# A change to a kernel

A Trainium2 kernel in Tile. Each change is traced through the code before it is run; then its result is given, and at the end why.

## The inputs

From the reference program:

~~~python
D_MODEL = 1024
BATCH = 1
SEQ = 256
DEPTH = 2
CHUNK = 64
D_MIX = D_MODEL
POOL_WINDOWS = (2, 4, 8, 16)
N_POOL_GROUPS = len(POOL_WINDOWS)
D_POOL = D_MIX // 4
POOL_GC = D_POOL // N_POOL_GROUPS
D_SGU = D_MIX // 2
SGU_HEADS = 4
SGU_HD = D_SGU // SGU_HEADS
SGU_BLOCK = 128
D_CONV = D_MIX - D_POOL - D_SGU
CONV_W = 3
D_IN = D_POOL + 2 * D_SGU + 3 * D_CONV
SPLITS = (D_POOL, D_POOL + D_SGU, D_POOL + 2 * D_SGU, D_POOL + 2 * D_SGU + D_CONV, D_POOL + 2 * D_SGU + 2 * D_CONV)
D_FF = (7 * D_MODEL) // 2
N_EXPERTS = 8
TOP_K = 2
N_DENSE = (DEPTH + 1) // 2
N_MOE = DEPTH // 2
EPS = 1e-6
Q_BLOCK = 128
D_MIX_2 = D_MODEL
N_HEADS = 8
QK_NOPE = 64
QK_ROPE = 32
QK_DIM = QK_NOPE + QK_ROPE
V_DIM = 64
Q_LORA = 384
KV_LORA = 256
ATTN_W = N_HEADS * V_DIM
CONV_W_2 = D_MIX_2 - ATTN_W
CONV_K = 31
D_FF_2 = 2816
ROPE_THETA = 10000.0
IN_COLS = Q_LORA + KV_LORA + QK_ROPE + 2 * CONV_W_2
_drawn_inputs = setup_inputs
def setup_inputs(seed=0):
    out = dict(first_inputs(seed))
    for name, value in second_inputs(seed + 1).items():
        if name != "x":
            out[name + "_2"] = value
    return out
def setup_inputs(seed=0):
    import zlib
    import numpy as np
    out = dict(_drawn_inputs(seed))
    spreads = {}
    factors = {'sgu_ln_b': 2.846,
     'router_b': 3.614,
     'ffn1_norm_2': 4.349,
     'mix_norm_2': 4.208,
     'q_latent_norm_2': 8.0,
     'kv_latent_norm_2': 8.0,
     'q_norm_2': 8.0,
     'k_norm_2': 8.0,
     'conv_ln_g_2': 4.111,
     'conv_ln_b_2': 4.411,
     'ffn2_norm_2': 5.109}
    for name, (base, spread) in spreads.items():
        noise = np.random.default_rng([zlib.crc32(name.encode()), seed]).standard_normal(out[name].shape)
        drawn = base * np.exp(spread * noise) if base else spread * noise
        out[name] = __import__('jax').numpy.asarray(drawn.astype(out[name].dtype))
    for name, factor in factors.items():
        out[name] = (out[name] * factor).astype(out[name].dtype)
    return out
~~~

## The kernel

This version passes the check below. Parts that the changes do not touch are left out, as marked.

~~~python
from collections import deque
from contextlib import ExitStack, nullcontext
import numpy as np
import concourse.bass as bass
import concourse.tile as tile
from concourse import mybir
from concourse._compat import with_exitstack
F32 = mybir.dt.float32
F32R = mybir.dt.float32r
BF16 = mybir.dt.bfloat16
AF = mybir.ActivationFunctionType
ALU = mybir.AluOpType
AX = mybir.AxisListType
PSUM = bass.MemoryType.PSUM
D = 1024
EPS = 1e-6
T = 256
NE = 8
F1 = 3584
F2 = 2816
HEADS = 8
QK = 96
TAPS = 31
SPLIT = 26
UNIT = 2048
RAW = 4
SLOTS = 96
GROUPS = SLOTS // 32
HL = 3
MORE = 2
LAG = 1
STAGES = ("mix0", "ffn0", "mix1", "moe", "f1_0", "mla0", "f2_0", "f1_1", "mla1", "f2_1")
def blocks_of(f):
    return [(f0, min(512, f - f0)) for f0 in range(0, f, 512)]
def moe_order():
    return [(e, b) for e in range(NE) for b in range(F1 // 512)]
# ... lines 37 to 57 left out
    before = np.broadcast_to(np.tril(np.ones((NE, NE), np.float32), -1).reshape(1, -1), (128, 64))
# ... lines 59 to 64 left out
    def add(key, ws, r0, rn, c0, cn, woven=1):
        ws = ws if isinstance(ws, list) else [ws]
        k = rn // 128 if woven > 1 else len(ws) * rn // 128
        plan.append((key, here[0], here[1], k, cn * len(ws) if woven > 1 else cn, [(*w, r0, rn, c0, cn) for w in ws], woven))
        here[1] += 1
    def cols(key, w, c0, cn, rows, cut):
        for i, r0 in enumerate(range(0, rows, cut)):
            add((key, i), w, r0, min(cut, rows - r0), c0, cn)
    def plan_ffn(key, gate, up, down, f):
        bl = blocks_of(f)
        def dn(b):
            for i in range(bl[b][1] // 256):
                add(((key, "d", b), i), down, bl[b][0] + i * 256, 256, 0, D)
        for b, (f0, w) in enumerate(bl):
            cols((key, "gu", b), [gate, up], f0, w, D, 128 * 1024 // w)
            if b:
                dn(b - 1)
        dn(len(bl) - 1)
    def plan_moe():
        seq = moe_order()
        def dn(e, b):
            for i in range(2):
                add(((("moe", e), "d", b), i), ("moe_w_down", (0, e)), b * 512 + i * 256, 256, 0, D)
        for i, (e, b) in enumerate(seq):
            for j in range(4):
                add(((("moe", e), "gu", b), j), [("moe_w_gate", (0, e)), ("moe_w_up", (0, e))], j * 256, 256, b * 512, 512, 4)
            if i >= LAG:
                dn(*seq[i - LAG])
        for s in seq[-LAG:]:
            dn(*s)
    def plan_mix(l):
        w = ("w_in", (l,))
        cols(("v", l), w, 768, 512, D, 512)
        cols(("a", l), w, 0, 256, D, D)
        cols(("gx", l), w, 1536, 512, D, 512)
        cols(("gb", l), w, 1280, 256, D, D)
        cols(("u", l), w, 256, 512, D, 512)
        for i, r in enumerate((0, 768, 256, 512)):
            add((("wo", l), i), ("w_out", (l,)), r, 256, 0, D)
    def plan_mla(l):
        w = ("w_in_2", (l,))
        cols(("ca", l), w, 672, 512, D, 512)
        cols(("cg", l), w, 1184, 512, D, 512)
        cols(("cq", l), w, 0, 384, D, 512)
        cols(("ck", l), w, 384, 288, D, 512)
        for i in range(2):
            add((("uq", l), i), ("w_uq_2", (l,)), 0, 384, 384 * i, 384)
        add((("ukv", l), 0), ("w_ukv_2", (l,)), 0, 256, 0, D)
        for i in range(4):
            add((("wo2", l), i), ("w_out_2", (l,)), 256 * i, 256, 0, D)
# ... lines 115 to 143 left out
class Stream:
    def __init__(self, tc, raw, hl, plan, arrays):
        self.last = None
        self.arrays = arrays
        self.tc, self.nc, self.raw, self.hl, self.plan = tc, tc.nc, raw, hl, plan
        self.loaded = self.cut = self.taken = 0
        self.tiles, self.parts = {}, {}
        self.free = deque((self.whole, len(plan)) for _ in range(RAW))
    def whole(self, pool=None, tag="raw", bufs=RAW):
        t = (pool or self.raw).tile([128, UNIT], F32, tag=tag, name="raw", bufs=bufs)
        return [t]
    def source(self, i):
        _, stage, u, k, n, *_ = self.plan[i]
        return self.arrays[f"w_{stage}"][u * 128:(u + 1) * 128, :k * n]
    def after(self):
        last = self.last
        here = last is not None and any(i is last for i in self.nc.cur_bb.bb.instructions)
        return self.tc.issue_after(last) if here else nullcontext()
# ... lines 162 to 177 left out
    def extend(self, places):
        self.free.extend(places)
        self.load()
    def ahead(self, upto):
        while self.cut < min(upto + 1, len(self.plan)) and self.plan[self.cut][1] != "moe":
# ... lines 183 to 186 left out
            h = self.hl.tile([128, UNIT], F32R, tag="wh", name="wh")
            l = self.hl.tile([128, UNIT], F32R, tag="wl", name="wl")
# ... lines 189 to 198 left out
    def hold(self, key):
        i = self.taken
        assert self.plan[i][0] == key and i == self.cut, (self.plan[i][0], key)
        self.load(i + 1)
        ts, place = self.tiles.pop(i)
        w = UNIT // len(ts)
        self.cut += 1
        self.taken += 1
        def cols(k, c, n):
            at = k * D + c
            return ts[at // w][:, at % w:at % w + n]
        return cols, place
    def give(self, units):
        for _, place in units:
            self.free.append(place)
        self.load()
    def take(self, key, more=2):
        i = self.taken
        assert self.plan[i][0] == key, (self.plan[i][0], key)
        self.ahead(i + more)
        self.taken += 1
        return self.parts.pop(i)
@with_exitstack
def model(ctx, tc, A, out, stages=STAGES):
    nc = tc.nc
    X_IN = A["x"]
    const = ctx.enter_context(tc.tile_pool(name="const", bufs=1))
    raw = ctx.enter_context(tc.tile_pool(name="raw", bufs=RAW))
    hlp = ctx.enter_context(tc.tile_pool(name="hl", bufs=HL))
    xp = ctx.enter_context(tc.tile_pool(name="xt", bufs=4))
    sm = ctx.enter_context(tc.tile_pool(name="small", bufs=6))
    tp = ctx.enter_context(tc.tile_pool(name="tmp", bufs=2))
    mm = ctx.enter_context(tc.tile_pool(name="mm", bufs=4, space=PSUM))
    acc = ctx.enter_context(tc.tile_pool(name="acc", bufs=4, space=PSUM))
    plan, ends = weight_plan(stages)
    moe_end = ends.get("moe")
    W = Stream(tc, raw, hlp, plan, A)
    X = [const.tile([128, D], F32, name=f"X{t}") for t in range(2)]
    c0 = const.tile([128, 512], F32, name="c0")
    nc.sync.dma_start(X[0], X_IN[0, 0:128, :])
    ident, tri, iota = (c0[:, i * 128:(i + 1) * 128] for i in range(3))
    before = c0[:, 384:448]
    cossin = c0[:, 448:512].rearrange("p (t c) -> p t c", t=2)
    mhalf = const.tile([128, 8], F32, name="mhalf")
    nc.gpsimd.memset(mhalf, -0.5)
    nc.scalar.activation(sm.tile([128, 8], F32, tag="s8", name="s8", bufs=8), mhalf, AF.Square)
    gcol = {"both": (const.tile([128, 16], F32, name="both"), 0, 8)}
    def load_rows(names, pool, tag, e, bufs=1):
        n = sum(k for _, k in names)
        p = pool.tile([128, 512], F32, tag=tag, name="rows", bufs=bufs)[:, :128]
        g = const.tile([128, n], F32, name="g_" + names[0][0])
# ... lines 250 to 255 left out
        def turn():
            ps = mm.tile([128, 512], F32, tag="mm", name="ps")
            nc.tensor.transpose(ps[:, :n], p[:n], ident[:n, :n])
            nc.vector.tensor_copy(g, ps[:, :n])
# ... lines 260 to 266 left out
    def gain(nm, l):
        g, r, n = gcol[nm]
        return g[:, r + l * n:r + (l + 1) * n]
    qkg = const.tile([QK, 4], F32, name="qkg")
    cw = const.tile([128, 2, 4, TAPS], F32, name="cw")
    def parameters(pool):
# ... lines 273 to 278 left out
        p = pool.tile([128, 512], F32, tag="rows2", name="rows")[:, :128]
        e.dma_start(p[0:2, :QK], A["q_norm_2"])
        e.dma_start(p[2:4, :QK], A["k_norm_2"])
        c = pool.tile([128, 512], F32, tag="rows3", name="taps")[:2 * TAPS]
        e.dma_start(c, A["conv_w_2"].rearrange("l k c -> (l k) c"))
        def turn():
# ... lines 285 to 288 left out
            ps = mm.tile([128, 512], F32, tag="mm", name="ps")
# ... lines 290 to 292 left out
            ps = mm.tile([128, 512], F32, tag="mm", name="ps")
# ... lines 294 to 297 left out
    if stages[0] != "mix0":
        with tc.tile_pool(name="rows", bufs=1) as pool:
            parameters(pool)()
    def bank(tag="mm"):
        p = mm if tag == "mm" else acc
        return p.tile([128, 512], F32, tag=tag, name=tag)
    def small(w=1):
        return sm.tile([128, w], F32, tag=f"s{w}", name=f"s{w}", bufs={1: 12, 8: 8}.get(w, 4))
    def rstd_of(ms, w=1):
        r = small(w)
        nc.gpsimd.tensor_scalar(r, ms, EPS, None, ALU.add)
        nc.gpsimd.tensor_tensor(r, r, mhalf[:, :w], op=ALU.pow)
        return r
    def mean_square(src, w, scale=None):
        ms = small()
        junk = tp.tile([128, D], F32, tag="junk", name="junk", bufs=1)
        nc.scalar.activation(junk[:, :w], src, AF.Square, scale=float(w) ** -0.5 if scale is None else scale, accum_out=ms)
        return ms
    def mul(outs, sh, sl, ks, part, first, last):
        h, l = part
        n = len(ks)
        for i, k in enumerate(ks):
            for o, (a, b), *r in outs:
                j = i + (r[0] if r else 0)
                nc.tensor.matmul(o, sh[:, k, :], h[:, j, a:b], start=first and i == 0, stop=False)
                nc.tensor.matmul(o, sh[:, k, :], l[:, j, a:b], start=False, stop=False)
            for o, (a, b), *r in outs:
                nc.tensor.matmul(o, sl[:, k, :], h[:, i + (r[0] if r else 0), a:b], start=False, stop=last and i == n - 1)
    def turn4(srcs, tag="mm"):
        ps = bank(tag)
        for j, s in enumerate(srcs):
            nc.tensor.transpose(ps[:, j * 128:(j + 1) * 128], s, ident)
        return ps[:, :len(srcs) * 128].rearrange("p (c t) -> p c t", t=128)
    def cut2(oh, ol, ps, g=None):
        n = ps.shape[1]
        src = ps
        if g is not None:
            src = tp.tile([128, 4, 128], F32, tag="t32", name="t32")[:, :n]
            nc.vector.tensor_tensor(src, ps, g.unsqueeze(2).to_broadcast([128, n, 128]), op=ALU.mult)
        nc.scalar.activation(oh, src, AF.Copy)
        nc.vector.tensor_tensor(ol, src, oh.bitcast(F32), op=ALU.subtract)
    def xt():
        x = xp.tile([128, 2, 8, 128], F32R, tag="x", name="xhl")
        return [x[:, 0], x[:, 1]]
    def quarters(dt, shape=(4, 128)):
        a = tp.tile([128, 2, 2, *shape], dt, tag="ghl", name="ghl")
        return [[a[:, i, t] for t in range(2)] for i in range(2)]
    class Norm:
        def __init__(self, g, post=None):
            self.g, self.post = g, post
            self.h, self.l, self.r = {}, {}, {}
        def turn(self, t):
            self.h[t], self.l[t] = xt()
            for j in range(2):
                ps = turn4([X[t][:, (4 * j + i) * 128:(4 * j + i + 1) * 128] for i in range(4)])
                cut2(self.h[t][:, 4 * j:4 * j + 4], self.l[t][:, 4 * j:4 * j + 4], ps, self.g()[:, 4 * j:4 * j + 4])
            r = rstd_of(mean_square(X[t], D))
            if self.post is not None:
                nc.vector.scalar_tensor_tensor(X[t], X[t], r, self.post, ALU.mult, ALU.mult)
                q = rstd_of(mean_square(X[t], D))
                nc.gpsimd.tensor_tensor(r, r, q, op=ALU.mult)
            self.r[t] = r
    class Last:
        def __init__(self, post=None):
            self.post = post
        def turn(self, t):
            cs = [slice(j * 512, (j + 1) * 512) for j in range(2)]
            if self.post is not None:
                a, b = (mean_square(X[t][:, c], 512, D ** -0.5) for c in cs)
                r = small()
                nc.gpsimd.tensor_scalar(r, a, b, EPS, ALU.add, ALU.add)
                nc.gpsimd.tensor_tensor(r, r, mhalf[:, :1], op=ALU.pow)
            for c, e in zip(cs, (nc.sync, nc.scalar)):
                if self.post is not None:
                    nc.vector.scalar_tensor_tensor(X[t][:, c], X[t][:, c], r, self.post[:, c], ALU.mult, ALU.mult)
                e.dma_start(out[0, t * 128:(t + 1) * 128, c], X[t][:, c])
    def residual(t, y, f=None):
        for j in range(2):
            xs = X[t][:, j * 512:(j + 1) * 512]
            if f is None:
                nc.vector.tensor_tensor(xs, y[t][j], xs, op=ALU.add)
            else:
                nc.vector.scalar_tensor_tensor(xs, y[t][j], f, xs, ALU.mult, ALU.add)
    def halves(y, t):
        return [(y[t][j], (j * 512, (j + 1) * 512)) for j in range(2)]
    def finish(keys, y, sh, sl, ks, nout, f=None, first=False):
        u = W.take(keys[0], 1)
        v = W.take(keys[1], 0)
        mul(halves(y, 0), sh[0], sl[0], ks[0], u, first, False)
        mul(halves(y, 0), sh[0], sl[0], ks[1], v, False, True)
        residual(0, y, f)
        mul(halves(y, 1), sh[1], sl[1], ks[0], u, first, False)
        nout.turn(0)
        W.ahead(W.taken + 1)
        for o in [[o] for o in halves(y, 1)] if isinstance(nout, Last) else [halves(y, 1)]:
            mul(o, sh[1], sl[1], ks[1], v, False, True)
        residual(1, y, f)
    def begin(keys, nin, n):
        ps = [bank(), bank()]
        u = W.take(keys[0], 1)
        v = W.take(keys[1], 0)
        for t in range(2):
            mul([(ps[t][:, :n], (0, n))], nin.h[t], nin.l[t], range(4), u, True, False)
            if t == 0:
                nin.turn(1)
                W.ahead(W.taken)
                mul([(ps[0][:, :n], (0, n))], nin.h[0], nin.l[0], range(4, 8), v, False, True)
        mul([(ps[1][:, :n], (0, n))], nin.h[1], nin.l[1], range(4, 8), v, False, True)
        return ps
    def project(key, parts, nin, n, kmap, tag="mm"):
        ps = [bank(tag), bank(tag)]
        for i in range(parts):
            u = W.take((key, i))
            for t in range(2):
                mul([(ps[t][:, :n], (0, n))], nin.h[t], nin.l[t], kmap[i], u, i == 0, i == parts - 1)
        return ps
    K2 = [range(0, 4), range(4, 8)]
    K1 = [range(0, 8)]
    def ffn(key, f, nin, nout, half=None):
        bl = blocks_of(f)
        nb = len(bl)
        y, gh, gl, g32 = [], {}, {}, {}
        def gate_up(b, between=lambda: None):
# ... lines 421 to 423 left out
            def part(t, i, u):
                if t not in ps:
                    ps[t] = [bank(), bank()]
                mul([(p[:, :w], (0, w), j * n) for j, p in enumerate(ps[t])], nin.h[t], nin.l[t], range(i * n, (i + 1) * n), u, i == 0, (i + 1) * n == 8)
# ... lines 428 to 444 left out
            g32[b] = [tp.tile([128, 512], F32, tag="g32", name="g32", bufs=4) for _ in range(2)]
# ... lines 446 to 449 left out
        def turn_g(b, tag="mm"):
            w = bl[b][1] // 128
            g = g32.pop(b)
            gh[b], gl[b] = quarters(F32R)
            for t in range(2):
                ps = turn4([g[t][:, i * 128:(i + 1) * 128] for i in range(w)], tag)
                cut2(gh[b][t][:, :w], gl[b][t][:, :w], ps)
        def down(b, i):
            if not y:
                y.extend([bank("acc") for _ in range(2)] for _ in range(2))
            u = W.take(((key, "d", b), i))
            for t in range(2):
                mul(halves(y, t), gh[b][t], gl[b][t], range(2 * i, 2 * i + 2), u, b == 0 and i == 0, False)
        for b in range(nb):
            gate_up(b, (lambda: turn_g(0, "acc")) if b == 1 else lambda: None)
            if b:
                down(b - 1, 0)
                turn_g(b)
                if b < nb - 1:
                    down(b - 1, 1)
        if bl[-1][1] == 512:
            down(nb - 2, 1)
            finish([((key, "d", nb - 1), i) for i in range(2)], y, gh[nb - 1], gl[nb - 1], [range(0, 2), range(2, 4)], nout, half)
        else:
            cat = [[Two(a[b1][t], a[b2][t]) for t in range(2)] for a in (gh, gl) for b1, b2 in [(nb - 2, nb - 1)]]
            finish([((key, "d", nb - 2), 1), ((key, "d", nb - 1), 0)], y, cat[0], cat[1], [range(2, 4), range(4, 6)], nout, half)
    class Two:
        def __init__(self, a, b):
            self.a, self.b = a, b
        def __getitem__(self, i):
            p, k, c = i
            return self.a[p, k, c] if k < 4 else self.b[p, k - 4, c]
    def mixer1_const(l, pool):
        c = {}
        c["c1"] = pool.tile([128, 2048], F32, name="c1")
        nc.sync.dma_start(c["c1"], A["cst1"])
        for nm, key, w in (("lg", "sgu_ln_g", 512), ("lb", "sgu_ln_b", 512), ("ps", "pool_scale", 256)):
            c[nm] = pool.tile([128, w], F32, name=nm)
            nc.sync.dma_start(c[nm], A[key][l][None, :].to_broadcast([128, w]))
        c["cw"] = pool.tile([128, 3, 256], F32, name="cw1")
        for k in range(3):
            nc.sync.dma_start(c["cw"][:, k], A["conv_w"][l, k][None, :].to_broadcast([128, 256]))
        c["pw"] = pool.tile([128, 2, 128], F32, name="pw")
# ... lines 493 to 496 left out
        c["bs"] = pool.tile([4, 128], F32, name="bs")
        nc.sync.dma_start(c["bs"], A["sgu_b"][l])
        c["ws"] = pool.tile([128, 4, 128], F32, name="ws")
        nc.sync.dma_start(c["ws"], A["sgu_w"][l].rearrange("h i j -> i h j"))
        return c
    def mixer1(l, nin, nout, c, pool):
# ... lines 503 to 505 left out
        def group(t, src, w, k0):
            r = rstd_of(mean_square(src, w))
            n = w // 128
            s = tp.tile([128, 512], F32, tag="gn", name="gn")
            nc.vector.tensor_scalar(s[:, :w], src, r, None, ALU.mult)
            return lambda: cut2(yh[t][:, k0:k0 + n], yl[t][:, k0:k0 + n],
                                turn4([s[:, i * 128:(i + 1) * 128] for i in range(n)]), gain("group_g", l)[:, k0:k0 + n])
        ps_v = begin([(("v", l), i) for i in range(2)], nin, 512)
        vn = []
        for t in range(2):
            v = tp.tile([128, 512], F32, tag="g32", name="vn", bufs=4)
# ... lines 517 to 543 left out
        wsT = pool.tile([128, 4, 128], F32, name="wsT")
# ... lines 545 to 547 left out
        bsT = pool.tile([128, 4], F32, name="bsT")
# ... lines 549 to 588 left out
        for t in range(2):
# ... lines 590 to 592 left out
            m = tp.tile([128, 512], F32, tag="g32", name="mixed", bufs=4)
# ... lines 594 to 618 left out
    def mla_const(l, pool):
        c = {}
        c["rg"] = pool.tile([128, 2, 32], F32, name="rg")
        for i, nm in enumerate(("q_norm_2", "k_norm_2")):
            nc.sync.dma_start(c["rg"][:, i], A[nm][l, 64:96][None, :].to_broadcast([128, 32]))
        c["neg"] = pool.tile([1, 64], BF16, name="neg")
        nc.gpsimd.memset(c["neg"], -1e30)
        c["low"] = pool.tile([1, 128], BF16, name="low")
        nc.gpsimd.memset(c["low"][:, 0:64], 1.0)
        nc.gpsimd.memset(c["low"][:, 64:128], 0.0)
        c["rot"] = pool.tile([128, 2, 2, 4, 16], F32, name="rot")
# ... lines 630 to 635 left out
        c["uT"] = pool.tile([128, 4, T + TAPS - 1], F32, name="uT")
        nc.gpsimd.memset(c["uT"][:, :, 0:TAPS - 1], 0.0)
        return c
    def rope(dst, src, rot, n):
        a, b = src[:, :, 0:16], src[:, :, 16:32]
        w = [rot[:, j].unsqueeze(1).to_broadcast([128, n, 16]) for j in range(4)]
        t1, t2, t3 = (tp.tile([128, 8, 16], F32, tag=f"rp{i}", name=f"rp{i}", bufs=1)[:, :n] for i in range(3))
        e = nc.gpsimd
        e.tensor_tensor(t1, a, w[0], op=ALU.mult)
        e.tensor_tensor(t2, b, w[1], op=ALU.mult)
        e.tensor_tensor(t3, a, w[2], op=ALU.mult)
        e.tensor_tensor(dst[:, :, 0:16], t1, t2, op=ALU.subtract)
        e.tensor_tensor(t1, b, w[3], op=ALU.mult)
        e.tensor_tensor(dst[:, :, 16:32], t3, t1, op=ALU.add)
    def mla(l, nin, nout, c, pool):
# ... lines 651 to 654 left out
        for t in range(2):
            b = tp.tile([128, 512], F32, tag="g32", name="ug", bufs=4)
# ... lines 657 to 659 left out
        cv = [pool.tile([128, T], F32, name=f"cv{i}") for i in range(4)]
        def tap(i, k):
            src = uT[:, i, k:k + T]
            w = cw[:, l, i, k:k + 1]
            if k == 0:
                nc.vector.tensor_scalar(cv[i], src, w, gain("conv_b_2", l)[:, i:i + 1], ALU.mult, ALU.add)
            else:
                nc.vector.scalar_tensor_tensor(cv[i], src, w, cv[i], ALU.mult, ALU.add)
        def pe_conv(i, k0):
            ps = bank("acc")
            for k in range(k0, TAPS):
                d = pool.tile([128, 128], F32, tag="diag", name="diag", bufs=4)
                nc.scalar.activation(d, ident, AF.Copy, scale=cw[:, l, i, k:k + 1])
                nc.tensor.matmul(ps[:, :T], d, uT[:, i, k:k + T], start=k == k0, stop=k == TAPS - 1)
            if k0:
                nc.vector.tensor_tensor(cv[i], ps[:, :T], cv[i], op=ALU.add)
            else:
                nc.scalar.activation(cv[i], ps[:, :T], AF.Identity, bias=gain("conv_b_2", l)[:, i:i + 1])
# ... lines 678 to 694 left out
        for t in range(2):
            s = tp.tile([128, 512], F32, tag="g32", name="cq", bufs=4)[:, :384]
# ... lines 697 to 703 left out
        for t in range(2):
            s = pool.tile([128, 288], F32, name=f"ck{t}")
# ... lines 706 to 708 left out
        for t in range(2):
            s = lat["k", t][0][:, 256:288]
            rp = tp.tile([128, 1, 32], F32, tag="rpk", name="rpk")
# ... lines 712 to 719 left out
        q_sb = [pool.tile([128, HEADS, QK], F32, tag="qk", name="q", bufs=2) for t in range(2)]
        kv = [pool.tile([128, HEADS, 128], F32, name=f"kv{t}") for t in range(2)]
# ... lines 722 to 736 left out
        for t in range(2):
            sq = tp.tile([128, D], F32, tag="junk", name="junk", bufs=1)[:, :768].rearrange("p (h d) -> p h d", h=8)
# ... lines 739 to 745 left out
        qT = [pool.tile([QK, 4, T], F32, name=f"qT{j}") for j in range(2)]
        kT = [pool.tile([QK, 4, T], F32, name=f"kT{j}") for j in range(2)]
        def heads_T(dst, src, g, t):
            for j in range(2):
                ps = bank()
                for h in range(4):
                    nc.tensor.transpose(ps[:QK, h * 128:(h + 1) * 128], src[:, 4 * j + h, :], ident)
                nc.scalar.activation(dst[j][:, :, t * 128:(t + 1) * 128], ps[:QK].rearrange("p (h t) -> p h t", h=4),
                                     AF.Copy, scale=qkg[:, 2 * g + l:2 * g + l + 1])
        for t in range(2):
            heads_T(qT, q_sb[t], 0, t)
            sk = tp.tile([128, D], F32, tag="junk", name="junk", bufs=1)[:, :512].rearrange("p (h d) -> p h d", h=8)
# ... lines 758 to 763 left out
            k = pool.tile([128, HEADS, QK], F32, tag="qk", name="k", bufs=2)
# ... lines 765 to 769 left out
        for t in range(2):
# ... lines 771 to 774 left out
            for h0 in range(0, HEADS, per):
# ... lines 776 to 785 left out
                p = tp.tile([128, 512], F32, tag="gn", name="gn")
# ... lines 787 to 791 left out
                pT = tp.tile([128, 4, 128], F32, tag="t32", name="t32")
# ... lines 793 to 799 left out
            b = tp.tile([128, 512], F32, tag="g32", name="at", bufs=4)
# ... lines 801 to 810 left out
        with tc.high_priority(offset=100):
            css = quarters(F32)[0]
            for t in range(2):
# ... lines 814 to 820 left out
                b = tp.tile([128, 512], F32, tag="g32", name="cn", bufs=4)
                nc.vector.tensor_scalar(b, ps, ag[:, 0:1], r, ALU.subtract, ALU.mult)
                ps = turn4([b[:, i * 128:(i + 1) * 128] for i in range(4)])
                s = css[t]
                for i in range(4):
                    nc.scalar.activation(s[:, i], ps[:, i], AF.Silu, scale=gain("conv_ln_g_2", l)[:, i:i + 1], bias=gain("conv_ln_b_2", l)[:, i:i + 1])
                cut2(ch[t][:, 4:8], cl[t][:, 4:8], s)
        finish([(("wo2", l), 2), (("wo2", l), 3)], y, ch, cl, [range(4, 6), range(6, 8)], nout)
    class Route:
        def __init__(self, pool, early):
            self.pool = pool
            self.gb = early.tile([128, D], F32, name="gb2")
            nc.sync.dma_start(self.gb, A["norm2_g"][1][None, :].to_broadcast([128, D]))
            self.rw = early.tile([128, 8, NE], F32, name="rw")
            nc.sync.dma_start(self.rw, A["router_w"][0].rearrange("(c p) e -> p c e", p=128))
            nc.vector.tensor_tensor(self.rw, self.rw, gain("norm2_g", 1).unsqueeze(2).to_broadcast([128, 8, NE]), op=ALU.mult)
            self.rb = early.tile([128, NE], F32, name="rb")
            nc.sync.dma_start(self.rb, A["router_b"][0][None, :].to_broadcast([128, NE]))
            self.ones = early.tile([128, 128], F32, name="ones")
            nc.gpsimd.memset(self.ones, 1.0)
            self.h, self.l = [], []
            self.lg, self.sel, self.one, self.pos, self.comb = (pool.tile([128, 2, NE], F32, name=n) for n in ("lg", "sel", "one", "pos", "comb"))
        def turn(self, t):
            hT = []
            for j in range(2):
                ps = turn4([X[t][:, (4 * j + i) * 128:(4 * j + i + 1) * 128] for i in range(4)])
                s = tp.tile([128, 4, 128], F32, tag="t32", name="t32")
                nc.scalar.activation(s, ps, AF.Copy)
                hT.append(s)
            r = rstd_of(mean_square(X[t], D))
            ps = bank()
            for k in range(8):
                nc.tensor.matmul(ps[:, :NE], hT[k // 4][:, k % 4, :], self.rw[:, k, :], start=k == 0, stop=k == 7)
            nc.vector.scalar_tensor_tensor(self.lg[:, t], ps[:, :NE], r, self.rb, ALU.mult, ALU.add)
            sel = self.choose() if t else None
            hn = tp.tile([128, D], F32, tag="junk", name="junk", bufs=1)
            h, l = xt()
            hf, lf = (a.rearrange("p c t -> p (c t)") for a in (h, l))
            nc.vector.scalar_tensor_tensor(hn, X[t], r, self.gb, ALU.mult, ALU.mult)
            nc.scalar.activation(hf, hn, AF.Copy)
            with tc.issue_after(sel.ins) if t else nullcontext():
                nc.vector.tensor_tensor(lf, hn, hf.bitcast(F32), op=ALU.subtract)
            self.h.append(hf)
            self.l.append(lf)
        def choose(self):
            n = [128, 2, NE, NE]
            mine, other = self.lg.unsqueeze(3).to_broadcast(n), self.lg.unsqueeze(2).to_broadcast(n)
            gt, eq = (tp.tile([128, 2, 64], F32, tag=f"rp{i}", name=f"rp{i}", bufs=1).rearrange("p t (e j) -> p t e j", e=NE) for i in range(2))
            nc.vector.tensor_tensor(eq, other, mine, op=ALU.is_equal)
            nc.vector.tensor_tensor(gt, other, mine, op=ALU.is_gt)
            nc.vector.tensor_tensor(eq, eq, before.rearrange("p (e j) -> p e j", e=NE).unsqueeze(1).to_broadcast(n), op=ALU.mult)
            nc.vector.tensor_tensor(gt, gt, eq, op=ALU.add)
            rank = tp.tile([128, 16], F32, tag="rp2", name="rp2", bufs=1)
            nc.vector.tensor_reduce(rank, gt, AX.X, ALU.add)
            rank = rank.rearrange("p (t e) -> p t e", t=2)
            sel = nc.vector.tensor_scalar(self.sel, rank, 1.5, None, ALU.is_lt)
            ps = bank()
            nc.tensor.matmul(ps[:, :NE], tri, self.sel[:, 0], start=True, stop=True)
            nc.tensor.matmul(ps[:, NE:2 * NE], tri, self.sel[:, 1], start=True, stop=False)
            nc.tensor.matmul(ps[:, NE:2 * NE], self.ones, self.sel[:, 0], start=False, stop=True)
            nc.vector.tensor_copy(self.pos, ps[:, :2 * NE].rearrange("p (t e) -> p t e", t=2))
            nc.vector.tensor_scalar(self.one, rank, 0.5, None, ALU.is_lt)
            return sel
        def gates(self):
            for t in range(2):
                top, ex, sm_, g1, g2, nm, s2 = small(8), small(), small(), small(), small(), small(), small(8)
                nc.vector.max(top, self.lg[:, t])
                nc.vector.tensor_scalar(nm, top[:, 0:1], -1.0, None, ALU.mult)
                nc.scalar.activation(ex, top[:, 1:2], AF.Exp, bias=nm)
                nc.vector.tensor_scalar(sm_, ex, 1.0, None, ALU.add)
                nc.vector.reciprocal(g1, sm_)
                nc.vector.tensor_tensor(g2, ex, g1, op=ALU.mult)
                nc.vector.tensor_tensor(s2, self.sel[:, t], self.one[:, t], op=ALU.subtract)
                nc.vector.tensor_scalar(s2, s2, g2, None, ALU.mult)
                nc.vector.scalar_tensor_tensor(self.comb[:, t], self.one[:, t], g1, s2, ALU.mult, ALU.add)
        def fullest(self):
            ps = bank()
            for i in range(2):
                nc.tensor.matmul(ps[:, :NE], self.ones, self.sel[:, i], start=i == 0, stop=i == 1)
            self.counts = self.pool.tile([1, NE + 1], mybir.dt.int32, name="counts")
            nc.vector.tensor_copy(self.counts[:, :NE], ps[0:1, :NE])
            most = small()
            nc.vector.tensor_reduce(most, ps[:, :NE], AX.X, ALU.max)
            nc.vector.tensor_copy(self.counts[:, NE:], most[0:1])
    def moe(R, nout, pool):
        nb = F1 // 512
        seq = moe_order()
        xe, S, y, yf, gT, prod, held = {}, {}, {}, {}, {}, {}, {}
        todo = deque()
        first, end = moe_end - 6 * len(seq), moe_end
        def lent(p, n):
            return lambda: [p.tile([128, UNIT], F32, tag=n, name="raw")]
        W.extend([(lent(hlp, n), end - 6) for n in ("wh", "wl") * HL] + [(lent(xp, "x"), end - 16), (lent(xp, "x"), first + 30 * LAG)]
                 + [(lent(tp, "ghl"), end)] * 2)
        def gather(p):
            S[p] = pool.tile([128, 2, 2, SLOTS], F32R, tag="S", name="S", bufs=2)
            for t in range(2):
                for e in range(2):
                    nc.vector.tensor_scalar(S[p][:, t, e], iota[:, :SLOTS], R.pos[:, t, 2 * p + e:2 * p + e + 1],
                                            R.sel[:, t, 2 * p + e:2 * p + e + 1], ALU.is_equal, ALU.mult)
            xe[p] = pool.tile([128, 8, 2, SLOTS], F32, tag="xe", name="xe", bufs=2)
            w = 2 * SLOTS
            for j in range(4):
                ps = bank()
                for i in range(2):
                    k = 2 * j + i
                    o = ps[:, i * w:(i + 1) * w]
                    for t in range(2):
                        s = S[p][:, t].rearrange("p e s -> p (e s)")
                        nc.tensor.matmul(o, R.h[t][:, k * 128:(k + 1) * 128], s, start=t == 0, stop=False)
                        nc.tensor.matmul(o, R.l[t][:, k * 128:(k + 1) * 128], s, start=False, stop=t == 1)
                v = ps[:, :2 * w].rearrange("p (k e s) -> p k e s", k=2, e=2)
                if j % 2:
                    nc.vector.tensor_copy(xe[p][:, 2 * j:2 * j + 2], v)
                else:
                    nc.scalar.activation(xe[p][:, 2 * j:2 * j + 2], v, AF.Copy)
        def strips(gs):
            return [(g, c) for g in gs for c in range(4 // len(gs))]
        def gate_up(i, gs):
            e, b = seq[i]
            if ("gu", i) not in held:
                held["gu", i] = [W.hold(((("moe", e), "gu", b), j)) for j in range(4)]
            units = held["gu", i]
            n = 256 * len(gs)
            ps = bank()
            for k in range(8):
                for j, (g, c) in enumerate(strips(gs)):
                    nc.tensor.matmul(ps[32 * j:32 * j + 32, :n], xe[e // 2][:, k, e % 2, 32 * g:32 * g + 32],
                                     units[k // 2][0](k % 2, c * n, n), start=k == 0, stop=k == 7)
            s = prod[i, gs] = tp.tile([128, 512], F32, tag="g32", name="gs", bufs=4)[:, :n // 2].rearrange("p (q c) -> p q c", c=128)
            v = ps[:, :n].rearrange("p (q s c) -> p q s c", s=2, c=128)
            nc.scalar.activation(s, v[:, :, 0], AF.Silu)
            nc.vector.tensor_tensor(s, v[:, :, 1], s, op=ALU.mult)
        def turn_g(i, gs):
            s, n = prod.pop((i, gs)), len(gs)
            ps = bank()
            for q in range(n):
                nc.tensor.transpose(ps[:, q * 128:(q + 1) * 128], s[:, q], ident)
            a = gT[i, gs] = pool.tile([128, n, 128], F32, tag=f"gT{gs[0]}", name="gT", bufs=LAG + 1)
            nc.scalar.activation(a, ps[:, :n * 128].rearrange("p (q c) -> p q c", q=n), AF.Copy)
        def down(i, gs):
            e, b = seq[i]
            if ("d", i) not in held:
                held["d", i] = [W.hold(((("moe", e), "d", b), j)) for j in range(2)]
            units = held["d", i]
            n, w = len(gs), 256 * len(gs)
            if b == 0:
                y[e, gs] = bank("acc")
            a, o = gT.pop((i, gs)), y[e, gs]
            for k in range(4):
                for j, (g, c) in enumerate(strips(gs)):
                    at = (k // n + (g - gs[0]) * 2) * 32
                    last = nc.tensor.matmul(o[32 * j:32 * j + 32, :w], a[:, k % n, at:at + 32], units[k // 2][0](k % 2, c * w, w),
                                            start=b == 0 and k == 0, stop=b == nb - 1 and k == 3)
            if b == nb - 1:
                if e not in yf:
                    yf[e] = pool.tile([SLOTS, D], F32, tag="yf", name="yf", bufs=1)
                    nc.gpsimd.memset(yf[e][64:SLOTS], 0.0)
                for j, (g, c) in enumerate(strips(gs)):
                    r, v = yf[e][32 * g:32 * g + 32, c * w:(c + 1) * w], o[32 * j:32 * j + 32, :w]
                    if j % 2:
                        nc.vector.tensor_copy(r, v)
                    else:
                        nc.scalar.activation(r, v, AF.Copy)
            return last.ins
        def back(e):
            yh, yl = (a.rearrange("p c t -> p (c t)")[:SLOTS] for a in xt())
            nc.scalar.activation(yh, yf[e], AF.Copy)
            nc.vector.tensor_tensor(yl, yf[e], yh.bitcast(F32), op=ALU.subtract)
            ST = pool.tile([SLOTS, 2, 128], F32R, tag="ST", name="ST", bufs=1)
            ps = bank()
            for t in range(2):
                nc.tensor.transpose(ps[:SLOTS, t * 128:(t + 1) * 128], S[e // 2][:, t, e % 2, :].bitcast(F32), ident)
            nc.scalar.activation(ST, ps[:SLOTS, :256].rearrange("p (t s) -> p t s", t=2), AF.Copy)
            def scatter(ts=range(2)):
                for t in ts:
                    for q in range(2):
                        ps = bank()
                        for n, a in enumerate((yh, yl)):
                            nc.tensor.matmul(ps, ST[:, t, :], a[:, q * 512:(q + 1) * 512], start=n == 0, stop=n == 1)
                        xs = X[t][:, q * 512:(q + 1) * 512]
                        nc.vector.scalar_tensor_tensor(xs, ps, R.comb[:, t, e:e + 1], xs, ALU.mult, ALU.add)
            todo.append(scatter)
        main, rest = (0, 1), (2,)
        n = len(seq)
        gather(0)
        loads, counts = nc.values_load_multi_w_load_instructions(R.counts[0:1, :NE + 1], min_val=0, max_val=T,
                                                             skip_runtime_bounds_check_because="the values are only compared")
        for i in range(n + LAG):
            j = i - LAG
            now, late = [], []
            if i < n:
                e, b = seq[i]
                with nullcontext() if i else tc.issue_after(next(x.ins for x in loads if x.ins.engine == mybir.EngineType.PE)):
                    gate_up(i, main)
                now.append(lambda: gate_up(i, rest))
            if i == 2:
                R.gates()
            if i == n - 2:
                nout.post = post_of(A["final_g"])
            while todo:
                todo.popleft()()
            if i == 2 * nb + 1:
                with tc.If(counts[NE] > SLOTS):
                    for base in range(SLOTS, T, 128):
                        second(R, base)
            behind = nullcontext()
            if j >= 0:
                behind = tc.issue_after(down(j, main))
                (now if i < n and seq[j][0] == e else late).append(lambda: down(j, rest))
            if i < n:
                now.append(lambda: turn_g(i, rest))
            for at, fs in ((j, late), (i, now)):
                if fs:
                    with tc.If(counts[seq[at][0]] > 64):
                        for f in fs:
                            f()
            if i < n:
                with behind:
                    turn_g(i, main)
            W.give(held.pop(("gu", i), []) + held.pop(("d", j), []))
            if j >= 0 and seq[j][1] == nb - 1:
                back(seq[j][0])
            if i < n and e % 2 == 1 and b == nb - 3 and e < NE - 1:
                gather(e // 2 + 1)
        last = todo.popleft()
        last((0,))
        nout.turn(0)
        last((1,))
        W.ahead(W.taken)
    def second(R, base):
        def copy(tag, src, shape=(4, 128)):
            o = tp.tile([128, *shape], F32, tag=tag, name="o2")
            nc.scalar.activation(o, src, AF.Copy)
            return o
        at = {u[0]: i for i, u in enumerate(plan)}
        def rows(key, c0):
            t = tp.tile([128, D], F32, tag="junk", name="w2", bufs=1).rearrange("p (k n) -> p k n", k=2)
            nc.sync.dma_start(t, W.source(at[key]).rearrange("p (k n) -> p k n", n=D)[:, :, c0:c0 + 512])
            return t
        def woven(key, i):
            t = tp.tile([128, D], F32, tag="junk", name="w2", bufs=1)
            for k in range(2):
                nc.sync.dma_start(t[:, k * 512:(k + 1) * 512].rearrange("p (j n) -> p j n", j=4),
                                  W.source(at[key])[:, k * D:(k + 1) * D].rearrange("p (j s n) -> p j s n", j=4, s=2)[:, :, i])
            return t.rearrange("p (k n) -> p k n", k=2)
        for e in range(NE):
            S2 = [tp.tile([128, 128], F32, tag="rp0", name="S2", bufs=1), tp.tile([128, 128], F32, tag="rp1", name="S2", bufs=1)]
            for t in range(2):
                nc.vector.tensor_scalar(S2[t], iota, float(base), R.pos[:, t, e:e + 1], ALU.add, ALU.is_equal)
                nc.vector.tensor_scalar(S2[t], S2[t], R.sel[:, t, e:e + 1], None, ALU.mult)
            x2 = [None, None]
            for j in range(2):
                ps = bank()
                for i in range(4):
                    k = 4 * j + i
                    for n, (t, a) in enumerate([(t, a) for t in range(2) for a in (R.h, R.l)]):
                        nc.tensor.matmul(ps[:, i * 128:(i + 1) * 128], a[t][:, k * 128:(k + 1) * 128].bitcast(F32), S2[t], start=n == 0, stop=n == 3)
                x2[j] = copy("t32", ps.rearrange("p (c t) -> p c t", c=4))
            y = [bank("acc"), bank("acc")]
            for b in range(F1 // 512):
                pg, pu = bank(), bank()
                for i, ps in enumerate((pg, pu)):
                    for k in range(8):
                        if k % 2 == 0:
                            r = woven(((("moe", e), "gu", b), k // 2), i)
                        nc.tensor.matmul(ps, x2[k // 4][:, k % 4, :], r[:, k % 2], start=k == 0, stop=k == 7)
                g = tp.tile([128, 512], F32, tag="gn", name="g2")
                nc.scalar.activation(g, pg, AF.Silu)
                nc.vector.tensor_tensor(g, pu, g, op=ALU.mult)
                gT = copy("gn", turn4([g[:, k * 128:(k + 1) * 128] for k in range(4)]))
                for k in range(0, 4, 2):
                    for q in range(2):
                        r = rows(((("moe", e), "d", b), k // 2), q * 512)
                        for j in range(2):
                            nc.tensor.matmul(y[q], gT[:, k + j, :], r[:, j], start=b == 0 and k + j == 0, stop=b == F1 // 512 - 1 and k + j == 3)
            ps = bank()
            for t in range(2):
                nc.tensor.transpose(ps[:, t * 128:(t + 1) * 128], S2[t], ident)
            ST = copy("gn", ps[:, :256].rearrange("p (t s) -> p t s", t=2), (2, 128))
            for q in range(2):
                ys = copy("gn", y[q], (512,))
                for t in range(2):
                    ps = bank()
                    nc.tensor.matmul(ps, ST[:, t, :], ys, start=True, stop=True)
                    xs = X[t][:, q * 512:(q + 1) * 512]
                    nc.vector.scalar_tensor_tensor(xs, ps, R.comb[:, t, e:e + 1], xs, ALU.mult, ALU.add)
    def norm_for(s, post, i=0):
        if s is None:
            return Last(post)
        nm, l = {"mix": ("norm1_g", s[3:]), "ffn": ("norm2_g", "0"), "f1_": ("ffn1_norm_2", s[3:]), "f2_": ("ffn2_norm_2", s[3:]),
                 "mla": ("mix_norm_2", s[3:])}[s[:3]]
        return Norm(lambda: gain("both" if nm == "ffn1_norm_2" and i else nm, int(l)), post)
    def post_of(ap):
        t = xp.tile([128, D], F32, tag="x", name="post")
        nc.sync.dma_start(t, ap[None, :].to_broadcast([128, D]))
        return t
    nin = None
    route = ExitStack()
    for i, s in enumerate(stages):
        nxt = stages[i + 1] if i + 1 < len(stages) else None
        if nxt == "moe" or s == "moe" and nin is None:
            rpool = route.enter_context(tc.tile_pool(name="route", bufs=1))
            W.extend([(lambda: W.whole(rpool, "rawx", MORE), moe_end)] * MORE)
        with ExitStack() as st:
            pool = st.enter_context(tc.tile_pool(name=f"st{i}", bufs=1))
            if nin is None:
                nin = Route(rpool, pool) if s == "moe" else norm_for(s, None)
                nin.turn(0)
                if s == "moe":
                    nin.turn(1)
                    nin.fullest()
            post = None
            if s.startswith("f2_"):
                post = post_of(A["post_norm_2"][int(s[3])])
            if nxt == "moe":
                nout = Route(rpool, pool)
            else:
                nout = norm_for(nxt, post, 1)
            if s.startswith("mix"):
                mixer1(int(s[3]), nin, nout, mixer1_const(int(s[3]), pool), pool)
                if nxt == "moe":
                    nout.turn(1)
                    nout.fullest()
            elif s == "ffn0":
                ffn("ffn0", F1, nin, nout)
            elif s == "moe":
                moe(nin, nout, pool)
            elif s.startswith("mla"):
                mla(int(s[3]), nin, nout, mla_const(int(s[3]), pool), pool)
            else:
                ffn(s, F2, nin, nout, 0.5)
            nin = nout
        if s == "moe":
            route.close()
    nin.turn(1)
_INS = [
    "x", "norm1_g", "w_in", "pool_w", "pool_scale", "sgu_ln_g", "sgu_ln_b", "sgu_w", "sgu_b", "conv_w", "group_g",
    "w_out", "norm2_g", "ffn_w_gate", "ffn_w_up", "ffn_w_down", "router_w", "router_b", "moe_w_gate", "moe_w_up",
    "moe_w_down", "final_g", "ffn1_norm_2", "ffn1_w_gate_2", "ffn1_w_up_2", "ffn1_w_down_2", "mix_norm_2", "w_in_2",
    "q_latent_norm_2", "w_uq_2", "kv_latent_norm_2", "w_ukv_2", "q_norm_2", "k_norm_2", "conv_w_2", "conv_b_2",
    "conv_ln_g_2", "conv_ln_b_2", "w_out_2", "ffn2_norm_2", "ffn2_w_gate_2", "ffn2_w_up_2", "ffn2_w_down_2", "post_norm_2",
]
def kernel(**inputs):
    import concourse.bacc as bacc
    from concourse.bass_utils import run_bass_kernel_spmd
    nc = bacc.Bacc("TRN2", target_bir_lowering=False, num_devices=1)
    given = {n: np.ascontiguousarray(np.asarray(inputs[n])) for n in _INS}
    given.update(constants())
    plan, _ = weight_plan(STAGES)
    streamed = {w[0] for u in plan for w in u[5]}
    given = {**{n: a for n, a in given.items() if n not in streamed}, **laid_out(plan, given)}
    args = {n: nc.dram_tensor(f"in_{n}_dram", a.shape, mybir.dt.from_np(a.dtype), kind="ExternalInput").ap() for n, a in given.items()}
    out = nc.dram_tensor("out_0_dram", (1, T, D), F32, kind="ExternalOutput").ap()
    with tile.TileContext(nc) as tc:
        model(tc, args, out)
    r = run_bass_kernel_spmd(nc, [{f"in_{n}_dram": a for n, a in given.items()}], core_ids=[0])
    return r.results[0]["out_0_dram"]
~~~

## The check

Each version is built for the chip and then run in the instruction-level simulator with its race detector on. The run must end, and the outputs must be finite and agree with the reference within bounds. A version can fail by a data race, a semaphore race, a deadlock, NaN or inf, wrong values, a read of memory that it has not written, or a refusal by the build. The simulator fills memory that was never written with NaN and refuses most reads of bytes that still belong to an earlier tile. Tile gives a tile its slot at its first write; tiles of one tag take their slots in the order in which the code first writes them, while other ready work may be reordered; a deadlock over slots is found when the kernel is built. The race detector takes semaphore waits and drains, with what follows from them, as order. Queue order serves between TensorE's matmuls and transposes, except in the row-tile case below; on another engine it does not order a compute instruction's write after an earlier compute instruction's read, whatever the distance. It also counts as data races, when nothing orders them, two engines on one PSUM bank and 32-partition quadrant, reads included; two matmuls from different row tiles of one tiling mode into one bank and quadrant; and two Pool instructions in which different Q7 cores both read or both write the same 16 partitions, the cores being counted from each operand's start partition. A wait on an engine's compute instruction covers its earlier compute instructions. Most reads of SBUF or PSUM bytes last written under another tensor's name are refused, padding included.

## Change 1, to the kernel above

~~~diff
--- before.py
+++ after.py
@@ -1020,7 +1020,7 @@
                 nout.post = post_of(A["final_g"])
             while todo:
                 todo.popleft()()
-            if i == 2 * nb + 1:
+            if i == 5 * nb + 3:
                 with tc.If(counts[NE] > SLOTS):
                     for base in range(SLOTS, T, 128):
                         second(R, base)
~~~

### Trace

1. The diff has one hunk, in `moe`. The guard `if i == 2 * nb + 1` becomes `if i == 5 * nb + 3`. With `nb = 3584 // 512 = 7`, the conditional overflow pass `second(R, base)` moves from i=15 to i=38. It touches PSUM tags `mm` and `acc`, `tp` tags `junk`, `rp0`, `rp1`, `t32` and `gn`, the DRAM weights, `X`, and the reads of `R.h`, `R.l`, `R.pos`, `R.sel`, `R.comb` and `counts[NE]`. No shape, dtype or index changes.

2. Is i=38 reached, once? `n = 56` and `range(n + LAG)` is 0..56, so yes. `base` takes 96 and 224, covering positions 96..255 as before.

3. What is live in `acc`? At i=15, j=14 and `seq[14] = (2, 0)`. Expert 1 was copied out at j=13, so all four banks were free. At i=38, j=37 and `seq[37] = (5, 2)`. `if b == 0: y[e, gs] = bank("acc")` ran at j=35 for main and, inside the If, for rest. Both banks stay open until j=41. This is the real difference: `second` now has two banks, not four.

4. Are two enough? Each expert in `second` asks for `y = [bank("acc"), bank("acc")]`, that is two. `ys = copy("gn", y[q], (512,))` is the last reader of each, so the next expert's pair waits for those copies, which precede it in code. Live total is 2 + 2 = 4, and `acc` has `bufs=4`. Expert 4's banks were read out at j=34 (i=35), before the If. Demand fits exactly.

5. Would a strict rotation put the second pair on expert 5's banks and deadlock? Order of `acc` tiles: experts 0..4, then 5 main and rest, then 32 tiles of `second`. Under rotation the third tile would wait for j=41, behind the If. The printed code tests this in `xp`, with four slots: `R.h`/`R.l` hold two until `gather(3)` at i=39, while `back(0)`..`back(4)` make five more `x` tiles by i=35. Rotation would stop there already. Slots therefore come from whatever is free, and the suspicion closes on `h, l = xt()` against `a.rearrange(...) for a in xt()`.

6. Do the open sums of expert 5 survive? Their matmuls at j=35, 36 used `start=b == 0 and k == 0`, and later ones add by set bits. The Trainium skill's PSUM page says a `first_mm` clears bits only in its own bank and written quadrants. The `start` matmuls of `second` go to its own `mm` and `acc` banks, since two live tiles never share one. The sums at j=37..41 continue on intact bits.

7. Are `R.h` and `R.l` still there? Last gather: `e % 2 == 1 and b == nb - 3 and e < NE - 1` gives e=5, b=4, i=39, `gather(3)`. i=38 comes before it, so the tiles' lifetime does not even grow. `R.comb` was written by `R.gates()` at i=2. `iota` and `ident` are constants.

8. `mm` banks at the If: `gate_up(38, main)` has its bank read by Silu and multiply ahead of the If in code, the same as at i=15. `turn_g(i, main)` comes after. Nothing holds a bank across it: `gather(2)` ran at i=25.

9. SBUF tags: `junk` is written in `moe` only by `second` and by the final norm. `rp0`/`rp1` were last used in `choose`. `t32` and `gn` have no holder in the loop. The lent places use `wh`, `wl`, `x` and `ghl`, none of which `second` writes. `g32` holds `prod[38, main]`, which `second` does not touch.

10. `X` order: `while todo` drains before the If. `back(4)` at i=35 was scattered at i=36, and `back(5)` comes at i=42. The adds are read-modify-write on tracked tiles, so only fp32 rounding order shifts. Every expert's overflow is still added once, before `nout.turn(0)`.

11. Register life: `counts[NE]` lives longer, while all nine values were already live together before i=15. The peak is not raised.

12. Issue hints: `behind = tc.issue_after(down(j, main))` is built after this If, as before. `load` is left out; `after()` checks `self.nc.cur_bb.bb.instructions`, and Ifs already occur every iteration.

13. Forecast: no fault found. The riskiest access is the pair of `acc` banks beside expert 5's open pair. It is closed by `bufs=4` in `acc` with `y = [bank("acc"), bank("acc")]`, and by free-slot allocation shown in `xp`. A pass is expected.

Verdict before the run: it passes the check (chance of passing: 88 in 100).

### Result

The version deadlocked.

~~~text
DeadlockException: Deadlock detected!
Tile yf_18663 (needed by I-18664, InstMemset from kernel.py::978) is waiting for a slot of tag 'yf' (without tag= or offset=, a tile's tag is its name) of pool 'st3' (bufs=1); all of that tag's slots are held by yf_17744.
Tile acc_8534 (needed by I-8489, BassTileConditionalBlock from kernel.py::1024) is waiting for a slot of tag 'acc' (without tag= or offset=, a tile's tag is its name) of pool 'acc' (bufs=4); only 2 of that tag's slots are held (by acc_8235, acc_8289), but this control-flow block can't start until as many are free as its body uses.
Tile raw_17256 (needed by I-17257, InstDMACopy from kernel.py::175) is waiting for a slot of tag 'ghl' of pool 'tmp' (bufs=2); all of that tag's slots are held by raw_8169, raw_8451.
If the tiles on a line above must be live at the same time, raise bufs= for their tag or give some of them another tag.
  line 1175, in kernel: with tile.TileContext(nc) as tc:
~~~

## Trying a fix

The `acc` line is the root. Block I-8489 waits although only two of four `acc` slots are held, because a control-flow block starts only when as many are free as its body uses. At i=38, j=37, expert 5's main and rest banks, opened at j=35, are held until j=41. The last of those `down` calls needs `turn_g`, whose `mm` bank is first written after the block's in code, so neither side can go on. `second` asks for two banks per expert, over many experts; step 4 counted only two live ones. The changed guard caused this. The `yf` and `ghl` lines are likely consequences. A repair that only moves the If, with `second` as it is, needs four free `acc` banks there, without returning to i=15. The code position i = e * nb + 1 supplies them: `down` for that expert's b=0 comes later. `5 * nb + 1`, i=36, also precedes `gather(3)` at i=39.

~~~diff
--- before.py
+++ after.py
@@ -1021,5 +1021,5 @@
             while todo:
                 todo.popleft()()
-            if i == 5 * nb + 3:
+            if i == 5 * nb + 1:
                 with tc.If(counts[NE] > SLOTS):
                     for base in range(SLOTS, T, 128):
~~~

At i=36, j=35, expert 4's main and rest banks were both copied out during i=35, and expert 5's are opened only after the If, so all four `acc` slots can become free, as at i=15. `back(4)` has been scattered by the `while todo` loop, and `R.h` and `R.l` still await `gather(3)`. No tile is added. The remaining risk is an unprinted stream line or another tag that the first deadlock hid. Chance of passing: 91 in 100.

The patched version passed the check.

The run confirms that the kernel with the overflow block at i=36 builds and passes the check; it was not run on a chip. It does not show the body's exact demand, or that every position `e * nb + 1` would pass. That the `yf` and `ghl` lines follow from the first stays likely, since both went with it. The patch cures the fault for the check, adds no order, and gives up two of the 23 trips by which the change delayed the block.

## Why change 1 failed

The deciding rule comes from the message: for a tag of which its body uses no tile already open, a conditional block starts only when as many slots are free as its body newly takes, at most `bufs`. It follows that a tile whose release has to wait for the block cannot supply one. With two of four slots free, the body's figure must be three or four; it is not printed. Before the change, i=15 stood ahead of `down` for block 0 of expert 2, when no `acc` bank was open.

On a chip. The build stops while the instructions are being ordered, so no program exists and nothing reaches a chip.

The trace in hindsight. Step 4 went wrong: "Live total is 2 + 2 = 4, and `acc` has `bufs=4`. Demand fits exactly." It assumed that the body takes banks one expert at a time, so that two suffice, because the copies of `y[q]` precede the next pair in code. It did not ask how many slots the block needs as a unit before it starts. The body asks for a pair in each of 8 experts and 2 bases, 32 tiles on a four-slot tag.

Step 3 had found the open pair and its release at j=41. The printed `2 * nb + 1` was the clue: it puts j on a multiple of `nb`, the one point in an expert's seven blocks at which no `acc` bank is open. The patched version keeps that form with `5 * nb + 1`.

Step 5 rightly dismissed rotation but tested no reservation; its `xp` count also omits the `lent(xp, "x")` places. Step 8 treated `mm` without asking for the block's whole demand. Step 13 then closed the `acc` risk with step 4's count, so its forecast of a pass fell with it.

To carry over. When a control-flow block is added or moved in a Tile kernel, or a tile is kept open across one, list for each pool tag its body uses the tiles that are open where the block stands and released only after it. For a tag of which the body itself uses none of these open tiles, compare the free slots with the number that the whole body newly takes (at most `bufs`), since they must be free before it starts, not with a count made one expert at a time.
